# A change to a kernel

A Trainium2 kernel in raw Bass. Each change is traced through the code before it is run; then its result is given, and at the end why.

## The inputs

From the reference program:

~~~python
D_MODEL = 1024
BATCH = 1
SEQ = 256
DEPTH = 2
GRID_W = 64
CTX_LEN = 256
N_MIXERS = 2
EXPAND = 2
D_INNER = EXPAND * D_MODEL
HG_HEAD_DIM = 128
HG_HEADS = D_INNER // HG_HEAD_DIM
HG_CHUNK = 32
N_HG_LAYERS = (DEPTH + 1) // 2
MLA_NOPE_DIM = 128
MLA_ROPE_DIM = 64
MLA_V_DIM = 128
MLA_HEADS = D_INNER // MLA_V_DIM
MLA_Q_RANK = D_MODEL // 4
MLA_KV_RANK = D_MODEL // 8
MLA_SCALE = (MLA_NOPE_DIM + MLA_ROPE_DIM) ** -0.5
N_MLA_LAYERS = DEPTH // 2
ROPE_THETA = 10000.0
ROPE_AXIS_DIM = MLA_ROPE_DIM // 2
Q_BLOCK = 128
NORM_EPS = 1e-6
N_Q_HEADS = 8
N_KV_HEADS = 2
HEAD_DIM = 64
Q_PER_KV = N_Q_HEADS // N_KV_HEADS
ATTN_WIDTH = N_Q_HEADS * HEAD_DIM
KV_WIDTH = N_KV_HEADS * HEAD_DIM
WINDOW = 128
BLOCK = 128
ROPE_BASE = 10000.0
POOL_GROUPS = 4
POOL_GROUP_DIM = 64
POOL_WIDTH = POOL_GROUPS * POOL_GROUP_DIM
POOL_WINDOWS = (2, 4, 8, 16)
FOURIER_GROUPS = 4
FOURIER_GROUP_DIM = 64
FOURIER_WIDTH = FOURIER_GROUPS * FOURIER_GROUP_DIM
N_BRANCHES = 3
D_FF = 2816
def setup_inputs(seed=0):
    out = dict(first_inputs(seed))
    for name, value in second_inputs(seed + 1).items():
        if name != "x":
            out[name + "_2"] = value
    return out
def setup_inputs(seed=0):
    import zlib
    import numpy as np
    out = dict(_drawn_inputs(seed))
    spreads = {}
    factors = {'mla_qa_norm': 2.774,
     'ctx_2': 4.292,
     'norm_mix_2': 8.0,
     'norm_ffn_2': 8.0,
     'attn_sink_2': 8.0,
     'pool_scale_2': 8.0}
    for name, (base, spread) in spreads.items():
        noise = np.random.default_rng([zlib.crc32(name.encode()), seed]).standard_normal(out[name].shape)
        drawn = base * np.exp(spread * noise) if base else spread * noise
        out[name] = __import__('jax').numpy.asarray(drawn.astype(out[name].dtype))
    for name, factor in factors.items():
        out[name] = (out[name] * factor).astype(out[name].dtype)
    return out
~~~

## The kernel

This version passes the check below. Parts that the changes do not touch are left out, as marked.

~~~python
import concourse.bass as bass
from concourse import mybir
from contextlib import ExitStack, contextmanager
import numpy as np
D = 1024
KT = D // 128
CTX = 256
LAT = 256
T = CTX + LAT
NG = T // 128
EPS = 1e-6
HG_HEADS = 16
PAIRS = HG_HEADS // 2
PC = 2 * T
UNITS = PC // 128
LEVELS = 7
MLA_HEADS = 16
QB_W = 192
KVB_W = 256
MLA_SCALE = float(192) ** -0.5
N_HEADS = 8
ATT_SCALE = float(64) ** -0.5
D_FF = 2816
FT = D_FF // 128
def wait_apart(eng, sem, value):
    if not isinstance(value, int):
        reg = eng.to_reg(value)
        eng.wait_ge(sem, 1)
        eng.wait_ge(sem, reg)
        return
    eng.wait_ge(sem, value)
def raised(n):
    return n + 1
class Steps:
    def __init__(self, eng, sem):
        self.eng, self.sem, self.n = eng, sem, 0
    def mark(self, ins):
        self.n = self.n + 1
        ins.then_inc(self.sem, 1)
    def settle(self):
        self.eng.wait_ge(self.sem, self.n)
    def link(self, ins):
        self.mark(ins)
        self.settle()
    @contextmanager
    def loop(self, first, end, per):
        base = self.n
        with self.eng.Fori(first, end) as i:
            self.n = base + (i - first) * per
            yield i
            if self.max_of(self.n) != base + (end - 1 - first) * per + per:
                raise ValueError(f"a turn links {self.max_of(self.n) - base - (end - 1 - first) * per} steps")
        self.n = base + (end - first) * per
    @staticmethod
    def max_of(v):
        return v if isinstance(v, int) else v.max_val
class Ring:
    WORDS = 12288
    def __init__(self, mem, loaded, used):
        self.mem, self.loaded, self.used = mem, loaded, used
        self.stages, self.count, self.loads = {}, 0, [0] * len(loaded)
        self.last = []
# ... lines 63 to 75 left out
    def slot(self, name, j):
        w = self.stages[name]["words"]
        return self.mem[:, j * w:(j + 1) * w]
    def wait_loaded(self, eng, name, j, turn):
        s = self.stages[name]
        eng.wait_ge(self.loaded[j], s["loads"][j] + 16 * s["parts"][j] * (turn + 1))
    def fill(self, sp, name, copies):
        s = self.stages[name]
        def turn_of(t, first):
            for j in range(s["slots"]):
                need = s["need"][j] if first else s["first"] + s["slots"] * (t - 1) + j + 1
                if not first or need:
                    wait_apart(sp, self.used, need)
                for dst, src in copies(j, t):
                    sp.dma_start(dst, src).then_inc(self.loaded[j], 16)
# ... lines 91 to 94 left out
def build(nc, w, const, out):
    F32, I32 = mybir.dt.float32, mybir.dt.int32
    ALU, ACT, AX = mybir.AluOpType, mybir.ActivationFunctionType, mybir.AxisListType.X
    V, S, PE = nc.vector, nc.scalar, nc.tensor
    ctx = ExitStack()
    with ctx:
        def sb(name, words, dt=F32):
            return ctx.enter_context(nc.sbuf_tensor(name, [128, words], dt))[:, :]
        def sem(name):
            return ctx.enter_context(nc.semaphore(name))
        ps = ctx.enter_context(nc.psum_tensor("ps", [128, 8, 512], F32))[:, :, :]
        STAT = 7
        def view(ap, *dims, at=0):
            return bass.AP(ap.tensor, ap.offset + at, [list(ap.ap[0])] + [list(d) for d in dims])
# ... lines 109 to 113 left out
        VEC = 520
        vecs = sb("vecs", VEC)
        COND, PRE, POST, MIX, FFN, FINAL, OG, QAG, KVG, PSC, ADAB, MODB, CONV = (
# ... lines 117 to 124 left out
        ARENA = 29100
        arena = sb("arena", ARENA)
        class Place:
            def __init__(self, at=0):
                self.at = at
            def __call__(self, words):
                a, self.at = self.at, self.at + words
                if self.at > ARENA:
                    raise ValueError(f"the arena is {self.at - ARENA} words short")
                return arena[:, a:a + words]
# ... lines 135 to 217 left out
        kt_full, kt_free, st_full, st_ready, o_full, o_squared, ms_full, rt_ready, o_ready = (
            sem("kt_full"), sem("kt_free"), sem("st_full"), sem("st_ready"), sem("o_full"), sem("o_squared"),
            sem("ms_full"), sem("rt_ready"), sem("o_ready"))
# ... lines 221 to 252 left out
        NORMS = [("hg_pre", 8), ("hg_post", 8), ("mla_pre", 8), ("qa", 2), ("kva", 1), ("mla_post", 8),
# ... lines 254 to 256 left out
        HNORMS = [("hg_pre", 2), ("mla_pre", 2), ("mix0", 2), ("ffn0", 2), ("mix1", 2), ("ffn1", 1)]
# ... lines 258 to 261 left out
        def norm_scalar(act, name, src, sq, n, between=lambda: None):
            k_n = dict(NORMS)[name]
            for k in range(k_n):
                S.activation(sq(k), src(k), ACT.Square).then_inc(squared, 1)
            between()
            act.wait_ge(stat_summed, norm_no[name] + 1)
            if norm_no[name]:
                act.wait_ge(normed, sq_base[name])
            S.activation(root[:, 0:n], ps[:, STAT, 0:n], ACT.Sqrt, bias=eps).then_inc(root_ready, 1)
        def norm_tensor(pe, name, sq, ones_, n):
            k_n = dict(NORMS)[name]
            if norm_no[name]:
                pe.wait_ge(root_ready, norm_no[name])
            for k in range(k_n):
                pe.wait_ge(squared, sq_base[name] + k + 1)
                mm = PE.matmul(ps[:, STAT, 0:n], ones_, sq(k), start=k == 0, stop=k == k_n - 1)
            mm.then_inc(stat_summed, 1)
        def norm_vector(dve, st, name, n):
            dve.wait_ge(root_ready, norm_no[name] + 1)
            st.link(V.reciprocal(rstd[:, 0:n], root[:, 0:n]))
        def modulate_coef(st, scale, gain):
            V.scalar_tensor_tensor(coef, scale, 1.0, view(gain, (1, 8), (0, 2)), ALU.add, ALU.mult).then_inc(coef_ready, 1)
        def normed_vector(name, src, c0, c1):
            for k in range(8):
                V.tensor_tensor(hT[:, k, c0:c1], src(k), rstd[:, 0:c1 - c0], ALU.mult).then_inc(normed, 1)
        def rows_scalar(act, name, first, end):
            def turn(t):
                for g in range(3):
                    wait_strip(act, name, 2 * g + 1, t)
                    S.activation(mod_rows[0:2, g % 2 * 512:g % 2 * 512 + 512], ps[0:2, 3 + g, :], ACT.Copy).then_inc(rows_kept, 1)
            if end - first == 1:
                turn(first)
            else:
                with act.Fori(first, end) as t:
                    turn(t)
        def modulate_scalar(act, name, shift, halves):
            act.wait_ge(coef_ready, h_no[name] + 1)
            for k in range(8):
                act.wait_ge(normed, sq_base[name] + k + 1)
                for c in halves:
                    cols = slice(c * 256, c * 256 + 256)
                    S.activation(hT[:, k, cols], hT[:, k, cols], ACT.Identity, scale=coef[:, k, c:c + 1],
                                 bias=shift[:, k, c:c + 1]).then_inc(h_ready, 1)
        FINAL_READY = h_base["ffn1"] + 8 + 8
        TAB_ALL = 16 * (1 + 10 + 8)
        rows = lambda ap: ap.rearrange("(k p) -> k p", p=128)
        rows2 = lambda ap: ap.rearrange("l (k p) -> (l k) p", p=128)
        VROWS = (112, 48, 96, 88, 88, 88)
        conv = w["conv_w_2"].rearrange("l c (k p) -> (l c k) p", p=128)
        VSRC = [((0, 0, 8), rows(w["c_ctx"])), ((0, 8, 16), rows2(w["c"])), ((0, 16, 24), rows(w["c_ctx_2"])),
# ... lines 312 to 316 left out
        N_VEC = len(VSRC) + 1
# ... lines 318 to 326 left out
        def strip(name, j, k):
            return ring.slot(name, j).rearrange("p (k n) -> p k n", k=k)
        HG_ORDER = (2, 3, 0, 4, 1)
        @block.sync
        def _(sp):
# ... lines 332 to 346 left out
            def mla_b(j, t):
                nope = ring.slot("mla_b", j)[:, 0:512].rearrange("p (k h c) -> p k h c", k=2, h=2)
                rope = ring.slot("mla_b", j)[:, 512:768].rearrange("p (k h c) -> p k h c", k=2, h=2)
                pair = t * 2 + j
                out_ = []
                for k in range(2):
                    src = wk["mla_w_qb"][0][:, k, bass.ds(pair * (2 * QB_W), 2 * QB_W)].rearrange("p (h c) -> p h c", h=2)
                    out_ += [(nope[:, k], src[:, :, 0:128]), (rope[:, k], src[:, :, 128:192])]
                return out_ + [(ring.slot("mla_b", j)[:, 768:1280], wk["mla_w_kvb"][0][:, 0, bass.ds(pair * (2 * KVB_W), 2 * KVB_W)])]
            ring.fill(sp, "mla_b", mla_b)
            ring.fill(sp, "mla_out", lambda j, t: [(strip("mla_out", j, 16), wk["mla_w_out"][0][:, :, bass.ds(t * 512 + j * 128, 128)])])
            for l in range(2):
                if l == 0:
                    ring.fill(sp, "mod0", lambda j, t: [(strip("mod0", j, 8), wk["w_mod_2"][0][:, :, bass.ds(t * 1536 + j * 256, 256)])])
                def w_in(j, t):
                    s = strip(f"in{l}", j, 8)
                    if j not in (1, 2):
                        return [(s, wk["w_in_2"][l][:, :, j * 256:j * 256 + 256])]
                    s = s.rearrange("p k (n h c) -> p k n h c", n=2, h=2)
                    return [(s[:, :, n, h, :], wk["w_in_2"][l][:, :, 256 + h * 256 + j * 128 - 128 + n * 64:][:, :, 0:64])
                            for n in range(2) for h in range(2)]
# ... lines 368 to 370 left out
                def merge(j, t):
                    if j < 3:
                        return [(strip(f"merge{l}", j, 8), wk["w_in_2"][l][:, :, bass.ds(t * 256 + (1280 + j * 1024), 256)])]
                    s = strip(f"merge{l}", 3, 8)
                    cols = bass.ds(t * 256, 256)
                    a = w["w_br_attn_2"][l].rearrange("(h j p) n -> h p j n", h=2, p=64)
                    return [(s[0:64, 0:4, :], a[0][:, :, cols]), (s[64:128, 0:4, :], a[1][:, :, cols]),
                            (s[:, 4:6, :], wk["w_br_pool_2"][l][:, :, cols]), (s[:, 6:8, :], wk["w_br_four_2"][l][:, :, cols])]
# ... lines 379 to 388 left out
        def wait_h(pe, name, k):
            pe.wait_ge(h_ready, h_base[name] + dict(HNORMS)[name] * (k + 1))
        def strip_used(mm):
            mm.then_inc(strips_used, 1)
        def comb(buf, h, u=None):
            n = (PC if u is None else 128) // (2 * h)
            return view(buf, (2 * h, n), (PC + h, 2), (1, h), at=0 if u is None else u * 128)
        def mods_tensor(pe, name, cond, first, end):
            def turned(g, t):
                pe.wait_ge(rows_kept, t * 3 + (mod_turn[name] * 3 + g + 1))
                for m in range(4):
                    col = t * 24 + (g * 8 + m * 2) if isinstance(t, int) else bass.ds(t * 24 + (g * 8 + m * 2), 2)
                    PE.matmul(ps[:, 6, col:col + 2] if isinstance(t, int) else ps[:, 6, col],
                              mod_rows[0:2, g % 2 * 512 + m * 128:g % 2 * 512 + m * 128 + 128], ident[0:2, 0:2],
                              start=True, stop=True).then_inc(mod_turned, 1)
            def turn(t):
                for j in range(6):
                    ring.wait_loaded(pe, name, j, t)
                    wj = strip(name, j, 8)
                    for k in range(8):
                        mm = PE.matmul(ps[0:2, 3 + j // 2, (j % 2) * 256:(j % 2) * 256 + 256], view(sil, (8, 2), at=cond + k), wj[:, k, :],
                                       start=k == 0, stop=k == 7)
                    strip_used(mm)
                    if j in (3, 5):
                        turned(j // 2 - 1, t)
                turned(2, t)
            if end - first == 1:
                turn(first)
            else:
                with pe.Fori(first, end) as t:
                    turn(t)
        def hg_project_tensor(pe, i, idx):
# ... lines 421 to 423 left out
            n = i * 10 + idx
            first_turn = isinstance(i, int) and i == 0
            if idx in (0, 1):
                if not first_turn:
                    pe.wait_ge(act_freed, i * 6 - 1 + idx)
            elif idx in (2, 3):
# ... lines 430 to 436 left out
            if j < 4:
                for k in range(8):
                    if first_turn and idx == 0:
                        wait_h(pe, "hg_pre", k)
                    mm = PE.matmul(bank, wj[:, k, m * 128:m * 128 + 128], hT[:, k, :], start=k == 0, stop=k == 7)
# ... lines 442 to 455 left out
        def wait_projected(eng, i, idx):
            if idx % 2:
                eng.wait_ge(strips_used, ring.stages["hg_in"]["first"] + i * 5 + (idx + 1) // 2)
            else:
                eng.wait_ge(proj_full, i * 5 + idx // 2 + 1)
        LV = (3, 4)
        KTB = (2, 5)
        STB = (3, 4, 2)
        OB = (6, 7)
        MSB = (5, 3)
        CHAIN = ((1, 0, 3), (0, 1, 2))
        def hg_scores_tensor(pe, i, term):
            if term == 0:
                pe.wait_ge(unpacked, i + 1)
                if not (isinstance(i, int) and i == 0):
                    pe.wait_ge(rt_ready, raised(i * 2))
            else:
                pe.wait_ge(kc_ready, i * LEVELS + term)
            for b in range(2):
                if term:
                    pe.wait_ge(lv_free, i * 16 + 2 * term + b - 1)
                for u in range(4 * b, 4 * b + 4):
                    dst = ps[:, LV[b], (u % 4) * 128:(u % 4) * 128 + 128]
                    if term == 0:
                        mm = PE.matmul(dst, k_sum[:, u * 128:u * 128 + 128], q_st[:, u * 128:u * 128 + 128], start=True, stop=True)
                    else:
                        mm = PE.matmul(dst, K_c[:, u * 128:u * 128 + 128], comb(Qw, 1 << (term - 1), u), start=True, stop=True)
                mm.then_inc(lv_full, 1)
        def hg_turn_tensor(pe, i):
            pe.wait_ge(merged, i * LEVELS + LEVELS)
            for n in range(4):
                if n >= 2:
                    pe.wait_ge(kt_free, i * 4 + n - 1)
                d, half = divmod(n, 2)
                for u in range(4):
                    c = d * PC + (half * 4 + u) * 128
                    mm = PE.transpose(ps[:, KTB[n % 2], u * 128:u * 128 + 128], Kw[:, c:c + 128], ident)
                mm.then_inc(kt_full, 1)
        def hg_states_tensor(pe, i):
            pe.wait_ge(kt_free, i * 4 + 4)
            pe.wait_ge(moved, i + 1)
            pe.wait_ge(lv_free, i * 16 + 16)
            for s in range(3):
                for hd in range(2):
                    for d in range(2):
                        g = CHAIN[d][s]
                        mm = PE.matmul(ps[:, STB[s], (hd * 2 + d) * 128:(hd * 2 + d) * 128 + 128],
                                       kTw[:, 1 - d, hd * 4 + g, :], v_w[:, g, hd * 128:hd * 128 + 128], start=True, stop=True)
                mm.then_inc(st_full, 1)
        def hg_out_tensor(pe, i):
            pe.wait_ge(st_ready, i + 1)
            for hd in range(2):
                for g in range(4):
# ... lines 509 to 513 left out
                    back = {0: 0, 3: 1, 2: 2}.get(g)
                    if back is not None:
                        parts.append((St[:, 0, hd, back, :], Qw[:, u * 128:u * 128 + 128]))
                    for n, (a, b) in enumerate(parts):
                        mm = PE.matmul(dst, a, b, start=n == 0, stop=n == len(parts) - 1)
                mm.then_inc(o_full, 1)
        def hg_mean_tensor(pe, i):
            for hd in range(2):
                pe.wait_ge(o_squared, i * 2 + hd + 1)
                PE.matmul(ps[:, MSB[hd], :], ones[128], o_sq[:, hd, :], start=True, stop=True).then_inc(ms_full, 1)
        def hg_core_after(pe, i, idx):
            if idx == 0:
                hg_scores_tensor(pe, i, 0)
            if idx < 7:
                hg_scores_tensor(pe, i, idx + 1)
            if idx == 7:
                hg_turn_tensor(pe, i)
            if idx == 8:
                hg_states_tensor(pe, i)
            if idx == 9:
                hg_out_tensor(pe, i)
                hg_mean_tensor(pe, i)
        def outer_tensor(pe, name, src, n, kts, freed, freed_base, ready, done=()):
            def turn(t, reused):
                for j in range(4):
# ... lines 539 to 544 left out
                    for k in range(k0, kts):
                        if not reused and j == 0:
                            ready(k)
                        mm = PE.matmul(ps[:, j, 0:n], wj[:, k, :], src(k), start=k == 0, stop=k == kts - 1)
# ... lines 549 to 552 left out
        def wait_strip(eng, name, j, t):
            s = ring.stages[name]
            eng.wait_ge(strips_used, t * s["slots"] + (s["first"] + j + 1))
        def mla_in_tensor(pe):
            ring.wait_loaded(pe, "mla_a", 0, 0)
# ... lines 558 to 586 left out
        def mla_pairs_tensor(pe):
            pe.wait_ge(qj_ready, 1)
            with pe.Fori(0, PAIRS // 2) as t:
                for j in range(2):
                    p = t * 2 + j
# ... lines 592 to 635 left out
        def base(l):
            return dict(combo=32 + 32 * l, pv=8 + 16 * l, rot=9 + 5 * l, qj=1 + 5 * l, pvk=8 + 4 * l,
                        full=5 * l, act=5 * l, dve=3 + 5 * l, br=12 * l, brd=6 * l, bract=4 * l)
        def in_tensor(pe, l):
# ... lines 640 to 666 left out
            for s, first_bank in ((3, 6), (4, 0)):
# ... lines 668 to 672 left out
                for n_g, g in enumerate(groups):
                    for k in range(8):
                        mm = PE.matmul(ps[:, first_bank + n_g // 2, (n_g % 2) * 256:(n_g % 2) * 256 + 256],
                                       hT[:, k, g * 128:g * 128 + 128], wj[:, k, :], start=k == 0, stop=k == 7)
                    if n_g == 1 and l == 0:
                        mm.then_inc(in_full, 1)
                strip_used(mm)
            pe.wait_ge(in_act_kept, b["act"] + 2)
            PE.matmul(ps[:, 2, 0:LAT], rotb, kb[:, CTX:T], start=True, stop=True).then_inc(rot_full, 1)
        def side_turned(pe, j, n):
            pe.wait_ge(rows_kept, j * 6 + (mod_turn["mod1"] * 3 + n + 1))
            for m in range(2):
                PE.matmul(ps[:, 0, n * 4 + m * 2:n * 4 + m * 2 + 2], mod_rows[0:2, n % 2 * 512 + m * 128:n % 2 * 512 + m * 128 + 128],
                          ident[0:2, 0:2], start=True, stop=True).then_inc(mod_turned, 1)
        def side_tensor(pe, j, n):
            if n:
                side_turned(pe, j, n - 1)
            ring.wait_loaded(pe, "mod1", n, j)
            wj = strip("mod1", n, 8)
            for k in range(8):
                mm = PE.matmul(ps[0:2, 0, 256:512], view(sil, (8, 2), at=16 + k), wj[:, k, :], start=k == 0, stop=k == 7)
            strip_used(mm)
        SIDE_OF = ((0, 1), (2, None), (3, 4), (5, None))
        def attend_tensor(pe, l):
# ... lines 697 to 703 left out
            with pe.Fori(0, 4) as j:
# ... lines 705 to 708 left out
                def scores(c):
                    h2, g = combos[c]
                    nk = CTX if g < 2 else T
                    if c >= 4:
                        pe.wait_ge(s_max, j * nc_ + (b["combo"] + c - 3))
                    PE.matmul(ps[:, 2 + c % 4, 0:nk], qj[h2 * 64:h2 * 64 + 64, g * 128:g * 128 + 128], kb[h2 * 64:h2 * 64 + 64, 0:nk],
                              start=True, stop=True).then_inc(s_full, 1)
                scores(0)
                scores(1)
                for s in range(nc_ // 2):
# ... lines 719 to 723 left out
                    for c in (2 * s, 2 * s + 1):
# ... lines 725 to 731 left out
                        mm.then_inc(pt_full, 1)
                    if l == 0 and SIDE_OF[s][1] is not None:
                        side_tensor(pe, j, SIDE_OF[s][1])
                    if s == 0:
# ... lines 736 to 810 left out
        def wait_merge(eng, l, t, m, bank):
            if m == 1 and bank in (0, 1, 2, 5):
                wait_strip(eng, f"merge{l}", min(bank, 3), t)
            else:
                eng.wait_ge(mg_full, t * 8 + (32 * l + (4 if m else 1) + bank))
        def out_tensor(pe, l):
            n, c0 = T - CTX * l, CTX * l
            pe.wait_ge(gates_ready, raised(24 * l + 24))
            for j in range(4):
                ring.wait_loaded(pe, f"out{l}", j, 0)
                wj = strip(f"out{l}", j, 8)
                for m in range(2):
                    for k in range(8):
                        if j == 0 and m == 0:
                            pe.wait_ge(y_ready, raised(8 * l + k + 1))
                        mm = PE.matmul(ps[:, 2 * j + m, 0:n], wj[:, k, m * 128:m * 128 + 128], yT[:, k, c0:T],
# ... lines 827 to 830 left out
        def up_tensor(pe, l):
            n, c0 = T - CTX * l, CTX * l
            name = f"up{l}"
            def turn(t, reused):
                for j in range(2):
# ... lines 836 to 839 left out
                    for m in range(2):
                        for k in range(8):
                            if not reused and j == 0 and m == 0:
                                wait_h(pe, f"ffn{l}", k)
                            mm = PE.matmul(ps[:, 2 * j + m, 0:n], wj[:, k, m * 128:m * 128 + 128], hT[:, k, c0:T],
# ... lines 845 to 849 left out
        XB = dict(hg_out=0, mla_out=8, out0=16, down0=24, out1=32, down1=40)
        @block.tensor
        def _(pe):
# ... lines 853 to 872 left out
            for idx in range(10):
                hg_project_tensor(pe, 0, idx)
            with pe.Fori(1, PAIRS) as i:
                for idx in range(10):
                    hg_project_tensor(pe, i, idx)
                    hg_core_after(pe, i - 1, idx)
            pe.wait_ge(act_freed, PAIRS * 6)
            EARLY = HG_HEADS - 2
            early = [(j, k) for j in range(2) for k in range(EARLY)]
            for idx in range(10):
                hg_core_after(pe, PAIRS - 1, idx)
                for j, k in early[4 * idx:4 * idx + 4]:
                    if k == 0:
                        ring.wait_loaded(pe, "hg_out", j, 0)
                    if j == 0 and k == 0:
                        pe.wait_ge(o_ready, raised(EARLY))
                    PE.matmul(ps[:, j, :], strip("hg_out", j, 16)[:, k, :], oz[:, k, :], start=k == 0, stop=False)
            def o_heads(k):
                if k >= EARLY:
                    pe.wait_ge(o_ready, raised(k + 1))
# ... lines 893 to 937 left out
        def hg_project_scalar(act, i, idx):
            wait_projected(act, i, idx)
            bank = ps[:, idx % 2, :]
            m = idx % 2
            first_turn = isinstance(i, int) and i == 0
            if idx < 4:
                d = 1 - idx // 2
                if idx == 0 and not first_turn:
                    act.wait_ge(unpacked, i)
                    act.wait_ge(moved, i)
                S.activation(f_st[:, d, m * T:m * T + T], bank, ACT.Sigmoid)
                S.activation(k_st[:, d, m * T:m * T + T], bank, ACT.Sigmoid, scale=-1.0).then_inc(act_freed, 1)
            elif idx < 8:
                if idx >= 6:
                    act.wait_ge(dve_freed, i * 4 + idx - 5)
                elif idx == 4 and not first_turn:
                    act.wait_ge(o_ready, raised(i * 2 - 2))
                S.activation(sg[:, m, :], bank, ACT.Sigmoid).then_inc(sig_ready, 1)
            else:
                S.activation(v_st[:, 2 * m:2 * m + 2, :], bank, ACT.Copy).then_inc(act_freed, 1)
        def hg_keys_scalar(act, i, term):
            if term == 1:
                act.wait_ge(unpacked, i + 1)
            else:
                act.wait_ge(merged, i * LEVELS + term - 1)
            h = 1 << (term - 1)
            S.activation(view(K_c, (2 * h, PC // (2 * h)), (h, 2), (1, h)), comb(Kw, h), ACT.Copy).then_inc(kc_ready, 1)
        def hg_turn_scalar(act, i):
            for n in range(4):
                act.wait_ge(kt_full, i * 4 + n + 1)
                d, half = divmod(n, 2)
                S.activation(kTw[:, d, half * 4:half * 4 + 4, :], ps[:, KTB[n % 2], :], ACT.Copy).then_inc(kt_free, 1)
        def hg_mean_scalar(act, i):
            for hd in range(2):
                act.wait_ge(o_full, raised(i * 2 + hd + 1))
                S.activation(o_sq[:, hd, :], ps[:, OB[hd], :], ACT.Square).then_inc(o_squared, 1)
            for hd in range(2):
                act.wait_ge(ms_full, i * 2 + hd + 1)
                S.activation(hg_root[hd], ps[:, MSB[hd], :], ACT.Sqrt, bias=eps).then_inc(rt_ready, 1)
        hg_root = (root, rstd)
        def y_scalar(act, name, n, base_):
            with act.Fori(0, 2) as t:
                for j in range(4):
                    wait_strip(act, name, j, t)
                    S.activation(view(hT, (1, n), at=t * (4 * T) + j * T), ps[:, j, 0:n], ACT.Copy).then_inc(y_kept, 1)
        def mla_scalar(act):
# ... lines 984 to 990 left out
            norm_scalar(act, "kva", lambda k: kva, lambda k: sqm[:, 2 * LAT:2 * LAT + T], T)
            with act.Fori(0, PAIRS // 2) as t:
                for j in range(2):
                    p = t * 2 + j
# ... lines 995 to 1008 left out
        def in_scalar(act, l):
            b = base(l)
            c0 = CTX * l
            act.wait_ge(in_full, b["full"] + 1)
            S.activation(kb, ps[:, 0, :], ACT.Copy).then_inc(in_act_kept, 1)
            for j in range(4):
                if j % 2:
                    wait_strip(act, f"in{l}", 1 + j // 2, 0)
                else:
                    act.wait_ge(in_full, b["full"] + 2 + j // 2)
                S.activation(q_raw[:, j, 0:T - c0], ps[:, 2 + j, 0:T - c0], ACT.Copy).then_inc(in_act_kept, 1)
        def attend_scalar(act, l):
# ... lines 1021 to 1024 left out
            with act.Fori(0, 4) as j:
                def exp(c):
                    nk = CTX if combos[c][1] < 2 else T
                    h2 = combos[c][0]
                    act.wait_ge(s_max, j * nc_ + (b["combo"] + c + 1))
                    S.activation(sc[:, c % 4, 0:nk], sc[:, c % 4, 0:nk], ACT.Exp, bias=stb[:, c % 4, 1:2],
                                 accum_out=stb[:, c % 4, 2:3])
                    S.activation(stb[:, c % 4, 3:4], sink[:, bass.ds(j + (l * 8 + h2 * 4), 1)], ACT.Exp,
                                 bias=stb[:, c % 4, 1:2]).then_inc(s_exp, 1)
                def keep(c):
                    h2, g = combos[c]
                    kgs = 2 if g < 2 else 4
                    act.wait_ge(pt_full, j * nc_ + (b["combo"] + c + 1))
                    if c % 2 == 0:
                        act.wait_ge(pv_full, j * (nc_ // 2) + (b["pv"] + c // 2))
                    S.activation(PTb[:, 0:kgs, (g % 2) * 128:(g % 2) * 128 + 128],
                                 ps[:, (6, 1)[c % 2], 0:kgs * 128].rearrange("p (g q) -> p g q", g=kgs), ACT.Copy).then_inc(pt_kept, 1)
                def side(n):
                    wait_strip(act, "mod1", n, j)
                    S.activation(mod_rows[0:2, n % 2 * 512:n % 2 * 512 + 256], ps[0:2, 0, 256:512], ACT.Copy).then_inc(rows_kept, 1)
                exp(0)
                exp(1)
                for s in range(nc_ // 2):
# ... lines 1048 to 1053 left out
                    keep(2 * s + 1)
                    if l == 0 and SIDE_OF[s][1] is not None:
                        side(SIDE_OF[s][1])
                act.wait_ge(pv_full, j * (nc_ // 2) + (b["pv"] + nc_ // 2))
                S.activation(view(brT, (1, T - CTX * l), at=j * T + CTX * l), ps[:, 7, CTX * l:T], ACT.Copy).then_inc(pv_kept, 1)
        def branches_scalar(act, l):
            b = base(l)
            ns = 2 - l
            for gp in range(2):
                act.wait_ge(br_full, b["br"] + 2 + 2 * ns + gp + 1)
                S.activation(brT[:, 4 + gp, l * 256:T], ps[:, gp, l * 256:T], ACT.Identity,
                             scale=vecs[:, PSC + 2 * l + gp:PSC + 2 * l + gp + 1]).then_inc(br_act_kept, 1)
            for ct in range(2):
                act.wait_ge(br_full, b["br"] + 4 + 2 * ns + ns * (ct + 1))
                S.activation(brT[:, 6 + ct, l * 256:T], ps[:, 6 + ct, l * 256:T], ACT.Copy).then_inc(br_act_kept, 1)
        def merge_scalar(act, l):
            n = T - CTX * l
            with act.Fori(0, 4) as t:
                for m in range(2):
                    act.wait_ge(mg_read, raised(t * 2 + (m + 8 * l)))
                    for j in range(3):
                        wait_merge(act, l, t, m, j)
                        S.activation(gts[:, j, 0:n], ps[:, j, 0:n], ACT.Sigmoid).then_inc(gates_ready, 1)
        def up_scalar(act, l):
            n = T - CTX * l
            def tap(k, f, part):
                return vecs[:, bass.ds(f + (CONV + (l * 3 + k) * 44 + part * FT), 1)]
# ... lines 1081 to 1094 left out
        def _(act):
# ... lines 1096 to 1099 left out
            def conditions():
                act.wait_ge(vec_ready, 1)
                S.activation(sil, vecs[:, 0:32], ACT.Sigmoid).then_inc(sig_c, 1)
                rows_scalar(act, "ada0", 0, 1)
# ... lines 1104 to 1109 left out
            for idx in range(10):
                hg_project_scalar(act, 0, idx)
            with act.Fori(1, PAIRS) as i:
                for idx in range(10):
                    if idx < LEVELS:
# ... lines 1115 to 1118 left out
                hg_mean_scalar(act, i - 1)
            for term in range(1, LEVELS + 1):
                hg_keys_scalar(act, PAIRS - 1, term)
            hg_turn_scalar(act, PAIRS - 1)
            hg_mean_scalar(act, PAIRS - 1)
            y_scalar(act, "hg_out", T, 0)
            act.wait_ge(y_kept, 8)
# ... lines 1126 to 1158 left out
        def hg_unpack_vector(dve, st, i):
            first = isinstance(i, int) and i == 0
            if not first:
                dve.wait_ge(o_full, raised(i * 2))
            dve.wait_ge(act_freed, i * 6 + 4)
            dve.wait_ge(dve_freed, i * 4 + 2)
            V.tensor_tensor(view(Qw, (PC, 2), (1, PC)), view(q_st, (0, 2), (1, PC)), f_st, ALU.mult)
            V.tensor_copy(Kw[:, 0:PC], k_st[:, 1, :])
            V.tensor_copy(Kw[:, PC:2 * PC], k_st[:, 0, :])
            if not first:
                dve.wait_ge(ms_full, i * 2)
            V.tensor_tensor(k_sum, k_st[:, 0, :], k_st[:, 1, :], ALU.add).then_inc(unpacked, 1)
        def hg_scores_vector(dve, st, i, term):
            src = [ps[:, LV[b], :].rearrange("p (u t) -> p u t", u=4) for b in range(2)]
            dst = [A_w[:, 4 * b:4 * b + 4, :] for b in range(2)]
            if term == 0:
                for b in range(2):
                    dve.wait_ge(lv_full, i * 16 + b + 1)
                    V.tensor_copy(dst[b], src[b]).then_inc(lv_free, 1)
                return
            h = 1 << (term - 1)
            n = PC // (2 * h)
            if term == 1:
                dve.wait_ge(moved, i + 1)
            dve.wait_ge(kc_ready, i * LEVELS + term)
            V.tensor_tensor(comb(Kw, h), comb(Kw, h), view(Tw, (2 * h, n), (-PC - h, 2), (0, h), at=PC + h), ALU.mult)
            dve.wait_ge(lv_full, i * 16 + 2 * term + 2)
            V.tensor_tensor(comb(Qw, h), comb(Qw, h), view(Tw, (2 * h, n), (PC - h, 2), (0, h), at=h), ALU.mult).then_inc(merged, 1)
            for b in range(2):
                mask = view(masks_i, (0, 4), (1, 128), at=(term - 1) * 128)
                V.copy_predicated(dst[b], mask, src[b]).then_inc(lv_free, 1)
            dve.wait_ge(merged, i * LEVELS + term)
            st.link(V.tensor_tensor(view(Tw, (PC, 2), (2 * h, n)), view(Tw, (PC, 2), (2 * h, n)),
                                    view(Tw, (PC, 2), (2 * h, n), at=h), ALU.mult))
        def hg_states_vector(dve, st, i):
            for s in range(3):
                dve.wait_ge(st_full, i * 3 + s + 1)
                for hd in range(2):
                    for d in range(2):
                        src = ps[:, STB[s], (hd * 2 + d) * 128:(hd * 2 + d) * 128 + 128]
                        dst = St[:, d, hd, s, :]
                        if s == 0:
                            ins = V.tensor_copy(dst, src)
                        else:
                            tot = Tw[:, d * PC + (hd * 4 + CHAIN[d][s]) * 128:][:, 0:1]
                            ins = V.scalar_tensor_tensor(dst, St[:, d, hd, s - 1, :], tot, src, ALU.mult, ALU.add)
                if s < 2:
                    st.link(ins)
                else:
                    ins.then_inc(st_ready, 1)
        def hg_gate_vector(dve, i, idx):
            m = idx % 2
            first_turn = isinstance(i, int) and i == 0
            dve.wait_ge(sig_ready, i * 4 + idx - 3)
            bank = ps[:, idx % 2, :]
            if idx < 6:
                if idx == 4 and not first_turn:
                    dve.wait_ge(lv_full, i * 16 - 14)
                V.tensor_tensor(q_st[:, m * T:m * T + T], bank, sg[:, m, :], ALU.mult).then_inc(dve_freed, 1)
            else:
                V.tensor_tensor(view(oz, (1, T), at=(i * 2 + m) * T), bank, sg[:, m, :], ALU.mult).then_inc(dve_freed, 1)
        def hg_read_vector(dve, st, i):
            for hd in range(2):
                dve.wait_ge(rt_ready, raised(i * 2 + hd + 1))
                zs = view(oz, (1, T), at=(i * 2 + hd) * T)
                V.reciprocal(hg_root[hd], hg_root[hd])
                st.link(V.tensor_tensor(o_tmp[:, hd, :], ps[:, OB[hd], :], zs, ALU.mult))
                V.scalar_tensor_tensor(zs, o_tmp[:, hd, :], vecs[:, OG:OG + 1], hg_root[hd], ALU.mult, ALU.mult).then_inc(o_ready, 1)
        def post_vector(dve, st, name, gate, gain, c0, n):
            st.link(V.tensor_tensor(coef, gate, view(gain, (1, 8), (0, 2)), ALU.mult))
            norm_vector(dve, st, name, n)
            for k in range(8):
                V.tensor_tensor(hT[:, k, 0:n], hT[:, k, 0:n], rstd[:, 0:n], ALU.mult).then_inc(normed, 1)
            for k in range(8):
                dve.wait_ge(normed, sq_base[name] + k + 1)
                for s in range(n // 256):
                    c = s + c0 // 256
                    cols = slice(c0 + s * 256, c0 + s * 256 + 256)
                    ins = V.scalar_tensor_tensor(xT[:, k, cols], hT[:, k, s * 256:s * 256 + 256], coef[:, k, c:c + 1],
                                                 xT[:, k, cols], ALU.mult, ALU.add)
                ins.then_inc(x_added, 1)
        def mod_vector(dve, name, turns, dst, bias):
            dve.wait_ge(mod_turned, (mod_turn[name] + turns) * 12)
            m = turns * 12
            V.tensor_tensor(dst, ps[:, 6, 0:2 * m].rearrange("p (m c) -> p m c", c=2), view(vecs, (1, m), (0, 2), at=bias),
                            ALU.add).then_inc(mod_ready, 1)
        def rope_vector(st, dst, raw, rot, cos, sin, tmp):
            V.tensor_tensor(tmp, rot, sin, ALU.mult)
            st.link(V.tensor_tensor(dst, raw, cos, ALU.mult))
            return V.tensor_tensor(dst, dst, tmp, ALU.add)
        def mla_vector(dve, st):
            wait_strip(dve, "mla_a", 0, 0)
            V.tensor_copy(qa.rearrange("p k t -> p (k t)"), ps[:, 0, :]).then_inc(in_dve_kept, 1)
            wait_strip(dve, "mla_a", 1, 0)
            V.tensor_copy(kva, ps[:, 1, :]).then_inc(in_dve_kept, 1)
            V.tensor_copy(kpe, ps[:, 2, :]).then_inc(in_dve_kept, 1)
            with dve.Fori(0, 2) as t:
                for j in range(4):
                    dve.wait_ge(z_signed, t * 4 + j + 1)
                    V.tensor_tensor(view(ozm, (1, T), at=(t * 8 + j * 2) * LAT), ps[:, 3 + j % 2, :], sgm[:, j % 2, :],
                                    ALU.mult).then_inc(z_kept, 1)
            norm_vector(dve, st, "qa", LAT)
            for k in range(2):
                V.scalar_tensor_tensor(qa[:, k, :], qa[:, k, :], vecs[:, QAG + k:QAG + k + 1], rstd[:, 0:LAT],
                                       ALU.mult, ALU.mult).then_inc(normed, 1)
            norm_vector(dve, st, "kva", T)
            V.scalar_tensor_tensor(kva, kva, vecs[:, KVG:KVG + 1], rstd, ALU.mult, ALU.mult).then_inc(normed, 1)
            dve.wait_ge(tab_loaded, TAB_ALL)
            dve.wait_ge(rot_full, 1)
            rope_vector(st, kpe[:, CTX:T], kpe[:, CTX:T], ps[:, 5, 0:LAT], cosm, sinm, krot).then_inc(qj_ready, 1)
            with st.loop(0, PAIRS // 2, 2 * 9) as t:
                for j in range(2):
                    p = t * 2 + j
# ... lines 1272 to 1283 left out
                    for c in range(4):
                        dve.wait_ge(s_exp, p * 4 + c + 1)
                        st.link(V.reciprocal(stm[:, c, 3:4], stm[:, c, 2:3]))
                        V.tensor_scalar(Pm[:, c, :], Pm[:, c, :], stm[:, c, 3:4], None, ALU.mult).then_inc(p_ready, 1)
                    dve.wait_ge(pv_full, p + 1)
                    zs = view(ozm, (1, T), at=p * T)
                    V.tensor_tensor(zs, ps[:, 6, :], zs, ALU.mult).then_inc(pv_kept, 1)
        def in_vector(dve, st, l):
# ... lines 1292 to 1294 left out
            for s, buf, bank in ((3, ub, 6), (4, fb, 0)):
                for n in range(2 - l):
                    if n == 0 and l == 0:
                        dve.wait_ge(in_full, b["full"] + 1 + s)
                    else:
# ... lines 1300 to 1304 left out
        def attend_vector(dve, st, l):
# ... lines 1306 to 1310 left out
            with st.loop(0, 4, 1 + 4 * nc_) as j:
# ... lines 1312 to 1332 left out
                def norm(c):
                    h2, g = combos[c]
                    nk = CTX if g < 2 else T
                    dve.wait_ge(s_exp, j * nc_ + (b["combo"] + c + 1))
                    st.link(V.tensor_tensor(stb[:, c % 4, 4:5], stb[:, c % 4, 2:3], stb[:, c % 4, 3:4], ALU.add))
                    st.link(V.reciprocal(stb[:, c % 4, 5:6], stb[:, c % 4, 4:5]))
                    V.tensor_scalar(sc[:, c % 4, 0:nk], sc[:, c % 4, 0:nk], stb[:, c % 4, 5:6], None, ALU.mult).then_inc(p_ready, 1)
                top(0)
# ... lines 1341 to 1351 left out
        def branches_vector(dve, l):
            b = base(l)
            ns = 2 - l
            for gp in range(2):
                dve.wait_ge(br_full, b["br"] + gp + 1)
                V.tensor_copy(pooled[:, gp, l * 256:T], ps[:, gp, l * 256:T]).then_inc(br_dve_kept, 1)
            for n in range(2 * ns):
                dve.wait_ge(br_full, b["br"] + 3 + n)
                if n >= 2:
                    dve.wait_ge(br_full, b["br"] + 4 + 2 * ns + n - 1)
                V.tensor_copy(fcs[:, n % 2, :], ps[:, 2 + n, :]).then_inc(br_dve_kept, 1)
        def merge_vector(dve, st, l):
            n, c0 = T - CTX * l, CTX * l
            with st.loop(0, 4, 2) as t:
                for m in range(2):
                    M = t * 2 + m
# ... lines 1368 to 1376 left out
        def add_gated(k, bank, gate, l):
            for c in range(l, 2):
                cols = view(xT, (1, 256), at=k * T + c * 256)
                ins = V.scalar_tensor_tensor(cols, ps[:, bank, (c - l) * 256:(c - l) * 256 + 256],
                                             gate(k, c), cols, ALU.mult, ALU.add)
            ins.then_inc(x_added, 1)
        def out_vector(dve, l):
            for j in range(4):
                for m in range(2):
                    k = 2 * j + m
                    if m == 0:
                        dve.wait_ge(out_full, 4 * l + j + 1)
                    else:
                        wait_strip(dve, f"out{l}", j, 0)
                    add_gated(k, k, lambda k, c: mod_b[l][:, 16 + k, c:c + 1], l)
        def up_vector(dve, st, l):
            n, ns = T - CTX * l, 2 - l
            def tap(k, f, part):
                return vecs[:, bass.ds(f + (CONV + (l * 3 + k) * 44 + part * FT), 1)]
# ... lines 1396 to 1406 left out
                            st.link(ins)
                        else:
                            ins.then_inc(conv_ready, 1)
                for j in range(2):
                    f = t * 2 + j
                    dve.wait_ge(sf_ready, f + (FT * l + 1))
                    st.link(V.tensor_tensor(acc[:, 2 * j, 0:n], acc[:, 2 * j, 0:n], acc[:, 2 * j + 1, 0:n], ALU.mult))
                    V.tensor_tensor(view(hid, (1, n), at=f * T), acc[:, 2 * j, 0:n], sgf[:, j, 0:n], ALU.mult).then_inc(hid_ready, 1)
        def down_vector(dve, l):
            with dve.Fori(0, 2) as t:
                for j in range(4):
                    wait_strip(dve, f"down{l}", j, t)
                    add_gated(t * 4 + j, j, lambda k, c: view(mod_b[l], (1, 1), at=(k + 40) * 2 + c), l)
        @block.vector
        def _(dve):
            st = Steps(dve, dve_step)
            V.memset(ones[1024], 1.0 / 1024)
            V.memset(ones[256], 1.0 / 256)
            V.memset(ones[128], 1.0 / 128)
            V.memset(eps, EPS)
            for n, raised_sem in enumerate((rt_ready, o_ready, z_kept, pt_kept, pv_kept, gates_ready, mg_read, y_ready, hid_ready, o_full)):
                V.memset(raise_at[:, n:n + 1], 0.0).then_inc(raised_sem, 1)
            for k in range(KT):
                dve.wait_ge(x_turned, k + 1)
                V.tensor_copy(xT[:, k, :], ps[:, k % 4, :]).then_inc(x_copied, 1)
            dve.wait_ge(msk_loaded, 16)
            dve.wait_ge(vec_loaded, 16 * N_VEC)
            dve.wait_ge(vec_turned, 1)
            V.tensor_copy(vecs[:, 0:432], ps[:, 6, 0:432])
            V.tensor_copy(vecs[:, 432:520], ps[:, 7, 0:88]).then_inc(vec_ready, 1)
            dve.wait_ge(sig_c, 1)
            V.tensor_tensor(sil, sil, vecs[:, 0:32], ALU.mult).then_inc(sil_ready, 1)
            xcol = lambda k: xT[:, k, :]
            norm_vector(dve, st, "hg_pre", T)
            normed_vector("hg_pre", xcol, 0, T)
            mod_vector(dve, "ada0", 2, mod_a[0], ADAB)
            dve.wait_ge(mod_ready, 1)
            modulate_coef(st, mod_a[0][:, 8:16, :], vecs[:, PRE:PRE + 8])
            for idx in range(4, 8):
                hg_gate_vector(dve, 0, idx)
            hg_unpack_vector(dve, st, 0)
            def core(i, gates, first=False):
                hg_scores_vector(dve, st, i, 0)
                for term in range(1, 8):
                    hg_scores_vector(dve, st, i, term)
                    if term == 1 and not first:
                        hg_read_vector(dve, st, i - 1)
                    if gates and term >= 4:
                        hg_gate_vector(dve, i + 1, term)
                hg_states_vector(dve, st, i)
                if gates:
                    hg_unpack_vector(dve, st, i + 1)
            core(0, True, True)
            with st.loop(2, PAIRS, LEVELS + 4) as i:
                core(i - 1, True)
            core(PAIRS - 1, False)
            hg_read_vector(dve, st, PAIRS - 1)
            dve.wait_ge(h_ready, h_end["hg_pre"])
            post_vector(dve, st, "hg_post", mod_a[0][:, 16:24, :], vecs[:, POST:POST + 8], 0, T)
            norm_vector(dve, st, "mla_pre", T)
            normed_vector("mla_pre", xcol, 0, T)
            mod_vector(dve, "ada1", 2, mod_a[1], ADAB + 24)
            dve.wait_ge(mod_ready, 2)
            dve.wait_ge(x_added, 8)
            modulate_coef(st, mod_a[1][:, 8:16, :], vecs[:, PRE + 8:PRE + 16])
            mla_vector(dve, st)
            for n in range(4):
                dve.wait_ge(x_turned, KT + n + 1)
                V.tensor_copy(xT[:, 2 * n:2 * n + 2, 0:CTX], ps[:, 4 + n, :].rearrange("p (k t) -> p k t", k=2)).then_inc(x_copied, 1)
            dve.wait_ge(h_ready, h_end["mla_pre"])
            post_vector(dve, st, "mla_post", mod_a[1][:, 16:24, :], vecs[:, POST + 8:POST + 16], CTX, LAT)
            for l in range(2):
                n, c0 = T - CTX * l, CTX * l
                def mix_coef():
                    dve.wait_ge(x_added, 16 + 16 * l)
                    modulate_coef(st, mod_b[l][:, 8:16, :], vecs[:, MIX + 8 * l:MIX + 8 * l + 8])
                if l == 1:
                    dve.wait_ge(mod_ready, 7)
                    mix_coef()
                norm_vector(dve, st, f"mix{l}", T)
                normed_vector(f"mix{l}", xcol, 0, T)
                if l == 0:
                    mod_vector(dve, "mod0", 4, mod_b[0], MODB)
                    dve.wait_ge(mod_ready, 3)
                    mix_coef()
                in_vector(dve, st, l)
                attend_vector(dve, st, l)
                branches_vector(dve, l)
                merge_vector(dve, st, l)
                out_vector(dve, l)
                dve.wait_ge(h_ready, h_end[f"mix{l}"])
                modulate_coef(st, mod_b[l][:, 32:40, :], vecs[:, FFN + 8 * l:FFN + 8 * l + 8])
                norm_vector(dve, st, f"ffn{l}", n)
                normed_vector(f"ffn{l}", lambda k: xT[:, k, c0:T], c0, T)
                up_vector(dve, st, l)
                down_vector(dve, l)
            norm_vector(dve, st, "final", LAT)
            normed_vector("final", lambda k: xT[:, k, CTX:T], 0, LAT)
            for n in range(4):
                dve.wait_ge(o_turned, n + 1)
                V.tensor_copy(o_out[:, :, n * 256:n * 256 + 256].rearrange("p g (k f) -> p k g f", k=2),
                              ps[:, n, :].rearrange("p (k g f) -> p k g f", k=2, g=2)).then_inc(out_kept, 1)
        def move_pool(pool, i):
            if not (isinstance(i, int) and i == 0):
                pool.wait_ge(o_full, raised(i * 2))
                pool.wait_ge(st_ready, i)
            wait_apart(pool, act_freed, i * 6 + 6)
            nc.gpsimd.tensor_copy(Tw, f_st.rearrange("p d c -> p (d c)"))
            nc.gpsimd.tensor_copy(v_w, v_st).then_inc(moved, 1)
        @block.gpsimd
        def _(pool):
            pool.dma_start(ident, const["ident"]).then_inc(tab_loaded, 16)
            pool.dma_start(masks_i, const["masks"]).then_inc(msk_loaded, 16)
            move_pool(pool, 0)
            with pool.Fori(1, PAIRS) as i:
                move_pool(pool, i)
            pool.wait_ge(o_ready, raised(2 * PAIRS))
            pool.dma_start(ctx2_in, w["ctx_2"][0].rearrange("(g p) d -> p g d", p=128)).then_inc(ctx2_loaded, 16)
            nc.gpsimd.memset(poolw, 0.0).then_inc(pool_step, 1)
# ... lines 1526 to 1533 left out
def tables():
# ... lines 1535 to 1545 left out
    out["cosm"] = np.tile(np.cos(ang).T, (4, 1)).astype(f)
    out["sinm"] = np.tile(np.sin(ang).T, (4, 1)).astype(f)
    def turn(half):
        r = np.zeros((128, 128), f)
        for p in range(128):
            if (p // half) % 2 == 0:
                r[p + half, p] = -1
            else:
                r[p - half, p] = 1
        return r
# ... lines 1556 to 1559 left out
    out["cosb"] = np.tile(np.cos(full).T, (2, 1)).astype(f)
    out["sinb"] = np.tile(np.sin(full).T, (2, 1)).astype(f)
# ... lines 1562 to 1584 left out
_INS = ["x", "c", "ctx", "c_ctx", "ctx_2", "ada_w", "ada_b", "norm_pre", "norm_post", "hg_w_in", "hg_o_norm", "hg_w_out",
# ... lines 1586 to 1588 left out
def kernel(**inputs):
# ... lines 1590 to 1593 left out
    def give(name, a):
        a = np.ascontiguousarray(a)
        arrays[name] = a
        return nc.dram_tensor(name, a.shape, mybir.dt.from_np(a.dtype), kind="ExternalInput").ap()
    w = {name: give(f"in_{name}_dram", inputs[name]) for name in _INS}
    const = {name: give(f"table_{name}_dram", a) for name, a in tables().items()}
    out = nc.dram_tensor("out_dram", (1, LAT, D), mybir.dt.float32, kind="ExternalOutput").ap()
# ... lines 1601 to 1604 left out
~~~

## The check

Each version is built for the chip and then run in the instruction-level simulator with its race detector on. The run must end, and the outputs must be finite and agree with the reference within bounds. A version can fail by a data race, a semaphore race, a deadlock, NaN or inf, wrong values, a read of memory that it has not written, or a refusal by the build. The simulator fills memory that was never written with NaN and refuses most reads of bytes that still belong to an earlier tile. The race detector takes semaphore waits and drains, with what follows from them, as order. Queue order serves between TensorE's matmuls and transposes, except in the row-tile case below; on another engine it does not order a compute instruction's write after an earlier compute instruction's read, whatever the distance. It also counts as data races, when nothing orders them, two engines on one PSUM bank and 32-partition quadrant, reads included; two matmuls from different row tiles of one tiling mode into one bank and quadrant; and two Pool instructions in which different Q7 cores both read or both write the same 16 partitions, the cores being counted from each operand's start partition. A wait on an engine's compute instruction covers its earlier compute instructions. Most reads of SBUF or PSUM bytes last written under another tensor's name are refused, padding included.

## Change 1, to the kernel above

~~~diff
--- before.py
+++ after.py
@@ -1217,11 +1217,12 @@
                 V.tensor_tensor(q_st[:, m * T:m * T + T], bank, sg[:, m, :], ALU.mult).then_inc(dve_freed, 1)
             else:
                 V.tensor_tensor(view(oz, (1, T), at=(i * 2 + m) * T), bank, sg[:, m, :], ALU.mult).then_inc(dve_freed, 1)
+        def hg_root_vector(dve, i, hd):
+            dve.wait_ge(rt_ready, raised(i * 2 + hd + 1))
+            V.reciprocal(hg_root[hd], hg_root[hd])
         def hg_read_vector(dve, st, i):
             for hd in range(2):
-                dve.wait_ge(rt_ready, raised(i * 2 + hd + 1))
                 zs = view(oz, (1, T), at=(i * 2 + hd) * T)
-                V.reciprocal(hg_root[hd], hg_root[hd])
                 st.link(V.tensor_tensor(o_tmp[:, hd, :], ps[:, OB[hd], :], zs, ALU.mult))
                 V.scalar_tensor_tensor(zs, o_tmp[:, hd, :], vecs[:, OG:OG + 1], hg_root[hd], ALU.mult, ALU.mult).then_inc(o_ready, 1)
         def post_vector(dve, st, name, gate, gain, c0, n):
@@ -1449,7 +1450,9 @@
                 hg_scores_vector(dve, st, i, 0)
                 for term in range(1, 8):
                     hg_scores_vector(dve, st, i, term)
-                    if term == 1 and not first:
+                    if term <= 2 and not first:
+                        hg_root_vector(dve, i - 1, term - 1)
+                    if term == 3 and not first:
                         hg_read_vector(dve, st, i - 1)
                     if gates and term >= 4:
                         hg_gate_vector(dve, i + 1, term)
@@ -1460,6 +1463,8 @@
             with st.loop(2, PAIRS, LEVELS + 4) as i:
                 core(i - 1, True)
             core(PAIRS - 1, False)
+            for hd in range(2):
+                hg_root_vector(dve, PAIRS - 1, hd)
             hg_read_vector(dve, st, PAIRS - 1)
             dve.wait_ge(h_ready, h_end["hg_pre"])
             post_vector(dve, st, "hg_post", mod_a[0][:, 16:24, :], vecs[:, POST:POST + 8], 0, T)
~~~

### Trace

1. Diff in order. Hunk 1: `hg_root_vector(dve, i, hd)` takes the wait `rt_ready >= raised(i*2+hd+1)` and the in-place reciprocal on `hg_root[hd]` (`root`, `rstd`) out of `hg_read_vector`, which keeps PSUM banks 6 and 7, `o_tmp`, `oz` and `o_ready`. Hunk 2: inside `core`, the two reciprocals run after terms 1 and 2, and the read of pair i-1 runs after term 3 instead of term 1. Hunk 3: after `core(PAIRS - 1, False)` both reciprocals come before the last read.

2. Is the reciprocal complete before `scalar_tensor_tensor` reads `hg_root[hd]`? The Trainium skill's VectorE page says same-engine read-after-write needs a semaphore. Both reciprocals stand before `st.link(V.tensor_tensor(o_tmp[:, hd, :] ...))`. That link waits for a later Vector instruction, which covers the earlier ones. The order holds for hd 0 and 1, and also in the tail.

3. Does the bank read still follow the Scalar squares of banks 6 and 7? `hg_mean_scalar` issues both Squares before its Sqrts. The waits for pair 0, `rt_ready >= 2` and `>= 3`, are met before the read after term 3. The ordering remains.

4. Can Scalar overwrite `hg_root` for the next pair too early? Its Sqrt waits on `ms_full`, whose matmul follows `hg_out_tensor`, which waits `st_ready >= i+1`. Vector raises `st_ready` in `hg_states_vector`, after the read and its later links. Rewriting banks 6 and 7 is held by the same wait.

5. Step count: `st.loop(2, PAIRS, LEVELS + 4)` expects 11. Seven term links, two in the read and two in the states make 11. The reciprocals are unmarked both before and after. The builder check is satisfied.

6. `o_ready` now rises later, so each waiter has to be traced. Scalar, `idx == 4`: `act.wait_ge(o_ready, raised(i * 2 - 2))`. For i = 2 this wants 3: one from the memset and two from pair 0, given in core(1) after term 3. Term 3 needs keys 3; the Scalar lines placing the keys are partly left out, with `if idx < LEVELS:` suggesting one per idx. Tensor scores for term 3 come at `idx == 2`, before projection 4. No printed line closes a cycle here. The arena map is left out, so whether `o_tmp` shares words with another buffer cannot be checked.

7. The next waiter is Tensor in the peeled last pair. The code is `for idx in range(10): hg_core_after(pe, PAIRS - 1, idx)`, then `for j, k in early[4 * idx:4 * idx + 4]`, with `if j == 0 and k == 0: pe.wait_ge(o_ready, raised(EARLY))`. EARLY = 16-2 = 14, so the wait wants 15. `early[0]` is (0, 0), so the wait falls at idx 0.

8. What has Tensor issued by then? `hg_core_after(pe, 7, 0)` issues terms 0 and 1 only. Each term raises `lv_full` twice, so its total is 7*16+4 = 116. Terms 2 and 3 belong to idx 1 and idx 2, after the wait in Tensor's program.

9. What has Vector raised on `o_ready`? The memset gives 1. core(1) to core(6) read pairs 0 to 5, giving 12 more: 13. Reaching 15 requires both heads of pair 6, read in core(7).

10. In the old core(7), that read followed term 1. Term 1 waits `lv_full >= 7*16+2*1+2` = 116, already available. Vector could therefore raise `o_ready` to 15 and release Tensor.

11. In the new core(7), term 1 passes at 116 and the first reciprocal runs, since `rt_ready` for pair 6 comes from `hg_mean_scalar(act, 6)` at the end of Scalar's i = 7 turn. Term 2 then waits `lv_full >= 7*16+2*2+2` = 118. Tensor stands at 116, blocked on `o_ready >= 15`, with `o_ready` at 13. Vector's only remaining raises lie after term 3, behind the 118 wait.

12. Could another engine break the cycle? `o_ready` is raised only by `hg_read_vector` and one memset among the printed lines, and `lv_full` only by `hg_scores_tensor`. Scalar's keys for term 2 wait on `merged` from term 1 and can run, but raise neither. Pool later waits `o_ready >= raised(16)` = 17 and raises neither. The `hg_out` strip load is no way round, because the wait follows it.

13. Middle trips do not meet this: in the loop i = 1..7 Tensor has no `o_ready` wait between core terms. The hunk 3 tail would be sound but is not reached.

14. Weighing: no ordering fault was established in the moved reciprocals or read. The Tensor wait at idx 0 against Vector's term 2 wait is a cycle on every schedule, independent of timing. Forecast: the run should stop in the last pair, Tensor on `o_ready` 15 and Vector on `lv_full` 118, a deadlock.

Verdict before the run: it deadlocks (chance of passing: 2 in 100).

### Result

The version deadlocked.

~~~text
DeadlockException: Deadlock detected!
simulate(): machine quiescent with 37 timeline(s) still parked — deadlock:
  core 0 I-1538: parked on SemWait { wait: SyncWait { sync_type: semaphore, id: 149, ant_name: Some("o_ready"), wait_mode: sem_ge_imm, wait_value: Some(15), wait_reg: None }, receive_overhead_ns: 29 }
  core 0 I-168: parked on SemWait { wait: SyncWait { sync_type: semaphore, id: 106, ant_name: Some("strips_used"), wait_mode: sem_ge_imm, wait_value: Some(53), wait_reg: None }, receive_overhead_ns: 0 }
  core 0 I-4691: parked on SemWait { wait: SyncWait { sync_type: semaphore, id: 140, ant_name: Some("merged"), wait_mode: sem_ge_imm, wait_value: Some(51), wait_reg: None }, receive_overhead_ns: 8 }
[cut]
~~~

## Trying a fix

Step 11 found it: `o_ready` 15 is Tensor's `raised(EARLY)`; `merged` 51 is Scalar's term 3 keys, 7*7+2, stalled behind Vector's term 2. The cut message shows no `lv_full` wait. The early matmuls must start after Tensor's term 3 at idx 2; this keeps Vector's new order.

~~~diff
--- before.py
+++ after.py
@@ -882,5 +882,5 @@
             for idx in range(10):
                 hg_core_after(pe, PAIRS - 1, idx)
-                for j, k in early[4 * idx:4 * idx + 4]:
+                for j, k in early[max(0, 4 * idx - 8):max(0, 4 * idx - 4)]:
                     if k == 0:
                         ring.wait_loaded(pe, "hg_out", j, 0)
~~~

At idx 2 Tensor has issued terms 0 to 3, so `lv_full` can reach 120, Vector's term 3 wait, and the read then raises `o_ready` to 15. The slices are empty at idx 0 and 1 and cover all 28 early matmuls in idx 2 to 8, in the same order. Banks 0 and 1 stay outside the core's banks. The remaining risk is a race that the deadlock hid, such as `o_tmp` sharing arena words in left-out lines. Chance of passing: 88 in 100.

The patched version passed the check.

The run confirms that the cycle is gone and that no race hid behind it; the patched version was not run on a chip. The patch cures the fault and keeps the whole change. It moves each group of early matmuls two values of idx later. The try's "must start after Tensor's term 3" is too strict: while Vector's read stays after term 3, it holds for the wait `o_ready >= 15` and for the matmuls of k = 12 and 13, which read the heads of pair 6. The matmuls of k = 0 to 11 read heads that `o_ready` 13 already covers, and in the old slices k = 12 first comes at idx 3, after term 3. So another place to mend is the wait itself: 13 before k = 0 and 15 before k = 12, with the slices as they were. That variant was not run.

## Why change 1 failed

The rule comes from the code: a wait is met only if its increments do not lie behind that wait. In the kernel before the change, the read of pair 6 followed term 1, whose scores Tensor issues at idx 0 ahead of its `o_ready` wait. A chip would hang too, since the debugging page of the Trainium skill names unsatisfiable semaphore waits as a cause of hangs; not run there.

The trace in hindsight. The forecast was right. Steps 7 to 11 decided it, and recounted they hold, as do the 11 links in step 5 and the 3 in step 6. Step 13's "Tensor has no `o_ready` wait between core terms" rests on left-out lines, since `hg_project_tensor` is only partly printed. Step 6 left open where the loop's keys are placed and whether `o_tmp` shares words. The patched version keeps the read after term 3 in every core that has one, the last included, and passes, so those doubts raise no fault the check sees. It also reaches the tail of hunk 3, which step 13 expected to be sound.

To carry over. When an increment is moved later in one engine's unrolled or looped body, check each peeled trip as well: list the waits it now stands behind, and see whether their producer is waiting for that increment, directly or through other waits.
